# A change to a kernel

A Trainium2 kernel in raw Bass for eight cores. Each change is traced through the code before it is run; then its result is given, and at the end why.

## The inputs

From the reference program:

~~~python
D_MODEL = 1024
BATCH = 32
SEQ = 256
DEPTH = 1
DEC_BATCH = 8
DEC_SEQ = 1024
PAST_LEN = 512
GRID_W = 64
N_HEADS = 8
HEAD_DIM = D_MODEL // (2 * N_HEADS)
ATTN_W = N_HEADS * 2 * HEAD_DIM
POOL_GROUPS = 4
POOL_WINDOWS = (2, 4, 8, 16)
POOL_W = D_MODEL // 2
POOL_GROUP_W = POOL_W // POOL_GROUPS
N_BRANCHES = 2
IN_W = 3 * ATTN_W + POOL_W + N_BRANCHES * D_MODEL
ROPE_THETA = 10000.0
ROPE_AXIS_DIM = HEAD_DIM // 2
ROPE_PAIRS = ROPE_AXIS_DIM // 2
Q_BLOCK = 128
N_GROUPS = 4
EXPERTS_PER_GROUP = 4
N_EXPERTS = N_GROUPS * EXPERTS_PER_GROUP
TOP_K_IN_GROUP = 2
D_EXPERT = D_MODEL // 2
ADA_CHUNKS = 6
EPS = 1e-6
kernel_name = 'hybrid_diffattn_pool_hmoe_prefix_step'
def setup_inputs(seed: int = 0) -> dict:
    key = jax.random.key(seed)
    ks = jax.random.split(key, 32)
    def nrm(k, shape, s):
        return jax.random.normal(k, shape, jnp.float32) * s
    def gain(k, shape):
        return 1.0 + nrm(k, shape, 0.02)
    D = D_MODEL
    return {
        'x_prompt': nrm(ks[0], (BATCH, SEQ, D), 1.0),
        'x_sample': nrm(ks[1], (DEC_BATCH, DEC_SEQ, D), 1.0),
        'c': nrm(ks[2], (DEC_BATCH, D), 1.0),
        'cache_k': nrm(ks[3], (DEC_BATCH, DEPTH, PAST_LEN, N_HEADS, 2 * HEAD_DIM), 1.0),
        'cache_v': nrm(ks[4], (DEC_BATCH, DEPTH, PAST_LEN, N_HEADS, 2 * HEAD_DIM), 1.0),
        'c_ctx': nrm(ks[5], (D,), 1.0),
        'w_ada': nrm(ks[6], (DEPTH, D, ADA_CHUNKS * D), 0.5 * D ** -0.5),
        'b_ada': nrm(ks[7], (DEPTH, ADA_CHUNKS * D), 0.02),
        'norm1_g': gain(ks[8], (DEPTH, D)),
        'w_in': nrm(ks[9], (DEPTH, D, IN_W), D ** -0.5),
        'b_gate': nrm(ks[10], (DEPTH, N_BRANCHES * D), 0.02),
        'q_norm_g': gain(ks[11], (DEPTH, HEAD_DIM)),
        'k_norm_g': gain(ks[12], (DEPTH, HEAD_DIM)),
        'lambda_q1': nrm(ks[13], (DEPTH, HEAD_DIM), 0.1),
        'lambda_k1': nrm(ks[14], (DEPTH, HEAD_DIM), 0.1),
        'lambda_q2': nrm(ks[15], (DEPTH, HEAD_DIM), 0.1),
        'lambda_k2': nrm(ks[16], (DEPTH, HEAD_DIM), 0.1),
        'subln_g': gain(ks[17], (DEPTH, 2 * HEAD_DIM)),
        'pool_w': nrm(ks[18], (DEPTH, POOL_GROUPS, POOL_GROUP_W, POOL_GROUP_W), POOL_GROUP_W ** -0.5),
        'pool_scale': gain(ks[19], (DEPTH, POOL_W)),
        'w_br_attn': nrm(ks[20], (DEPTH, ATTN_W, D), ATTN_W ** -0.5),
        'w_br_pool': nrm(ks[21], (DEPTH, POOL_W, D), POOL_W ** -0.5),
        'w_out': nrm(ks[22], (DEPTH, D, D), D ** -0.5),
        'norm2_g': gain(ks[23], (DEPTH, D)),
        'router_group_w': nrm(ks[24], (DEPTH, D, N_GROUPS), D ** -0.5),
        'router_group_b': nrm(ks[25], (DEPTH, N_GROUPS), 0.01),
        'router_expert_w': nrm(ks[26], (DEPTH, D, N_EXPERTS), D ** -0.5),
        'router_expert_b': nrm(ks[27], (DEPTH, N_EXPERTS), 0.01),
        'expert_w_gate': nrm(ks[28], (DEPTH, N_EXPERTS, D, D_EXPERT), D ** -0.5),
        'expert_w_up': nrm(ks[29], (DEPTH, N_EXPERTS, D, D_EXPERT), D ** -0.5),
        'expert_w_down': nrm(ks[30], (DEPTH, N_EXPERTS, D_EXPERT, D), D_EXPERT ** -0.5),
    }
~~~

## The kernel

This version passes the check below. Parts that the changes do not touch are left out, as marked.

~~~python
import numpy as np
import concourse.bass as bass
import concourse.mybir as mybir
from concourse.bass_utils import run_bass_kernel_spmd
F32 = mybir.dt.float32
BF16 = mybir.dt.bfloat16
I32 = mybir.dt.int32
U32 = mybir.dt.uint32
AF = mybir.ActivationFunctionType
ALU = mybir.AluOpType
AX = mybir.AxisListType
EPS = 1e-6
NCORES = 8
LAMBDA_INIT = 0.8 - 0.6 * 1.0
BIG = 1.0e9
ISZ = {F32: 4, BF16: 2, I32: 4, U32: 4}
ENGS = ['sp', 'act', 'pool', 'dve', 'pe']
class Sched:
# ... lines 19 to 25 left out
        self.region = None
# ... lines 27 to 50 left out
        for st, cnt in free:
# ... lines 52 to 59 left out
    def add(self, eng, fn, ins=(), outs=(), kin=(), kout=(), dma=None, after=()):
# ... lines 61 to 96 left out
        self.ops.append(dict(eng=eng, fns=fns, deps=deps, dma=dma, reg=self.region))
        return idx
    def load_regs(self, eng, names, ap, row):
        def fn(e):
            ins = None
            for i, nm in enumerate(names):
                r = e.alloc_register("%s_%s" % (eng, nm))
                ins = e.reg_load(r, ap[0:1, i:i + 1])
                self.regs[(eng, nm)] = r
            return ins
        self.add(eng, fn, [row], ())
    def mm(self, out, lhsT, rhs, start, stop, skip=False):
        if skip:
            return self.add('pe', lambda e: e.matmul(out, lhsT, rhs, start=start, stop=stop, skip_group_check=True),
                            [lhsT, rhs], [out])
        return self.add('pe', lambda e: e.matmul(out, lhsT, rhs, start=start, stop=stop), [lhsT, rhs], [out])
    def tr(self, out, in_, ident):
        return self.add('pe', lambda e: e.transpose(out, in_, ident), [in_, ident], [out])
    def act(self, out, in_, func, bias=None, scale=None, accum_out=None):
        kw = {}
        ins = [in_]
        outs = [out]
        if bias is not None:
            kw['bias'] = bias
            if not isinstance(bias, float):
                ins.append(bias)
        if scale is not None:
            kw['scale'] = scale
            if not isinstance(scale, float):
                ins.append(scale)
        if accum_out is not None:
            kw['accum_out'] = accum_out
            outs.append(accum_out)
        return self.add('act', lambda e: e.activation(out, in_, func, **kw), ins, outs)
    def tt(self, eng, out, in0, in1, op):
        return self.add(eng, lambda e: e.tensor_tensor(out, in0, in1, op), [in0, in1], [out])
    def ts(self, eng, out, in0, s1, s2, op0, op1):
        ins = [in0] + [s for s in (s1, s2) if s is not None and not isinstance(s, float)]
        if op1 is None:
            return self.add(eng, lambda e: e.tensor_scalar(out, in0, s1, None, op0), ins, [out])
        return self.add(eng, lambda e: e.tensor_scalar(out, in0, s1, s2, op0, op1), ins, [out])
    def stt(self, out, in0, scalar, in1, op0, op1):
        ins = [in0, in1] + ([] if isinstance(scalar, float) else [scalar])
        return self.add('dve', lambda e: e.scalar_tensor_tensor(out, in0, scalar, in1, op0, op1), ins, [out])
    def red(self, out, in_, op):
        return self.add('dve', lambda e: e.tensor_reduce(out, in_, AX.X, op), [in_], [out])
    def recip(self, out, in_):
        return self.add('dve', lambda e: e.reciprocal(out, in_), [in_], [out])
    def cp(self, eng, out, in_):
        if eng == 'act':
            return self.add('act', lambda e: e.copy(out, in_), [in_], [out])
        return self.add(eng, lambda e: e.tensor_copy(out, in_), [in_], [out])
    def memset(self, eng, ap, val):
        return self.add(eng, lambda e: e.memset(ap, val), (), [ap])
    def dma(self, q, out, in_, key, slow=False, kin=(), kout=()):
        if slow:
            return self.add(q, lambda e: e.dma_start(out=out, in_=in_, allow_slow_non_contiguous=True),
                            [in_], [out], kin, kout, dma=key)
        return self.add(q, lambda e: e.dma_start(out=out, in_=in_), [in_], [out], kin, kout, dma=key)
    def emit(self, final_wait_eng='sp'):
# ... lines 157 to 176 left out
        eng_sem = {e: nc.alloc_semaphore(name='sem_' + e) for e in ENGS}
# ... lines 178 to 199 left out
        def emit_op(eng, i, v, waited):
# ... lines 201 to 207 left out
            for num in sorted(need):
                s, val = need[num]
                if waited.get(num, 0) < val:
# ... lines 211 to 218 left out
        def run_stream(ename, eng):
# ... lines 220 to 257 left out
            if ename == final_wait_eng:
                for s, v in finals:
                    if waited.get(s.num, 0) < v:
# ... lines 261 to 280 left out
        self.S = S
# ... lines 282 to 299 left out
    def acquire(self):
        j = self.next_acq
        assert j < self.next_dma, "weight ring deadlock: unit %d not yet issued" % j
        self.next_acq += 1
        return self.views(j), j
    def release(self, j):
        self.rel.add(j)
        self.pump()
def build_program():
    nc = bass.Bass("TRN2", target_bir_lowering=False)
    def din(name, shape):
        return nc.dram_tensor(name, list(shape), F32, kind="ExternalInput").ap()
    def dout(name, shape):
        return nc.dram_tensor(name, list(shape), F32, kind="ExternalOutput").ap()
# ... lines 314 to 326 left out
    ew_down = din("ew_down", (16, 512, 1024))
    ident_d = din("ident", (128, 128))
# ... lines 329 to 331 left out
    def dscr(name, shape, dt):
        return nc.dram_tensor(name, list(shape), dt, kind="Internal").ap()
# ... lines 334 to 340 stand in the diff
    nv = dout("nv", (1024, 1024))
    S = Sched(nc)
    def A(name, shape, dt, gran=None):
        h = nc.alloc_sbuf_tensor(name, shape, dt)
        S.track(h, int(np.prod(shape[1:])) * ISZ[dt], gran)
        return h
    ring = A("ring", [128, 5, 4096], BF16)
    hT = A("hT", [128, 8, 1024], BF16, 32)
    X1 = A("X1", [128, 8192], F32)
    x1 = X1[:].rearrange("p (t d) -> p t d", t=8)
# ... lines 351 to 354 left out
    mrgT = accb[:, 8192:16384].rearrange("p (h t) -> p h t", h=8)
    mrg_f = ACC[:, 4096:8192]
    KR = A("KR", [128, 8 * 1536], BF16)
    kT = KR[:].rearrange("p (h t) -> p h t", h=8)
    mixT = A("mixT", [128, 4, 1024], BF16)
    PL = A("PL", [128, 4096], F32)
    PLb = PL[:].bitcast(BF16)
    xst = [A("xst%d" % i, [128, 1024], F32) for i in range(2)]
    xn = [A("xn%d" % i, [128, 1024], BF16) for i in range(2)]
    ident = A("identb", [128, 128], BF16)
# ... lines 365 to 369 left out
    modT2 = A("modT2", [128, 48, 2], F32)
    a1T2 = A("a1T2", [128, 8, 2], F32)
    a2T2 = A("a2T2", [128, 8, 2], F32)
    g1b = A("g1b", [128, 1024], F32)
    g2b = A("g2b", [128, 1024], F32)
    CPA = A("cpka", [128, 72], F32)
    CPB = A("cpkb", [128, 1808], F32, 4)
# ... lines 377 to 386 left out
    n2gT, bgT, pscT, rb_b, rtab, dtab = cpb(8), cpb(16), cpb(4), cpb(20), cpb(64), cpb(96)
    poolw = A("poolw", [128, 4, 128], BF16)
    rw = A("rw", [128, 8, 20], BF16)
    ss = A("ss", [128, 8], F32)
    rstd = A("rstd", [128, 8], F32)
    ss8 = A("ss8", [128, 2, 8], F32)
    rs8 = A("rs8", [128, 2, 8, 1], F32)
    ss8c = A("ss8c", [128, 2, 8], F32)
# ... lines 395 to 404 stand in the diff
    trib = A("trib", [128, 128], BF16)
    onesb = A("onesb", [128, 128], BF16)
    cnt = A("cnt", [128, 16], F32)
    cnti = A("cnti", [128, 20], I32)
    dmy = A("dmy", [128, 64], F32)
# ... lines 410 to 412 left out
    PSALL = nc.alloc_psum_tensor("psall", [128, 4096], F32)
    S.track(PSALL, 16384, 2048)
    PSALLb = PSALL[:].bitcast(BF16)
    PS = [PSALL[:, i * 512:(i + 1) * 512] for i in range(8)]
    PSb = [PSALLb[:, i * 1024:(i + 1) * 1024] for i in range(8)]
    def cols(w, c0, n, kc, off=0):
# ... lines 419 to 436 left out
    W = WRing(S, ring, units)
    def xload(p):
        for tile in range(8):
            S.dma('sp', x1[:, tile, :], x[p * 1024 + tile * 128: p * 1024 + (tile + 1) * 128, :], ('xl', tile))
    def cload(dst, src, key, q='sp', slow=False):
        S.dma(q, dst, src, key, slow=slow)
# ... lines 443 to 453 left out
    hb8 = KR[:, 0:8320].rearrange("p (t c) -> p t c", t=8)
    hb8i = KR[:].bitcast(I32)[:, 0:4160].rearrange("p (t c) -> p t c", t=8)
    hbx = KR[:].bitcast(F32)[:, 0:4160].rearrange("p (t c) -> p t c", t=8)[:, :, 512:520]
# ... lines 457 to 467 left out
    def ada_cols(u, bank=7):
        (wv,), wj = W.acquire()
        m2 = PS[bank][:, 0:96].rearrange("p (c j) -> p c j", j=2)
# ... lines 471 to 479 left out
        for kc in range(8):
            S.mm(PS[banks[0]][:, 0:512], screp1[:, kc, :], wv[:, kc, :], kc == 0, kc == 7)
        for kc in range(8):
# ... lines 483 to 493 left out
    def late_consts():
# ... lines 495 to 498 left out
        lt = lam_t[:].rearrange("p (a d) -> p a d", a=2)
        S.tt('dve', lt, lb[:, :, 0, :], lb[:, :, 1, :], ALU.mult)
        S.red(lam_s[:, 0:2], lt, ALU.add)
        S.act(lam_s[:, 2:4], lam_s[:, 0:2], AF.Exp)
        S.tt('dve', lam_s[:, 4:5], lam_s[:, 2:3], lam_s[:, 3:4], ALU.subtract)
        S.ts('dve', lam_s[:, 5:6], lam_s[:, 4:5], LAMBDA_INIT, -1.0, ALU.add, ALU.mult)
# ... lines 505 to 530 stand in the diff
            for c in range(8):
                bv = PSb[banks[c // 2]].rearrange("p (c t) -> p c t", c=2)
                dst = hT[:, c, blk * 512:(blk + 1) * 512]
                if c % 2 == 0:
# ... lines 535 to 546 stand in the diff
            for jt in range(4):
                S.dma('pool', mixT[:, jt, :], ck[jt * 128:(jt + 1) * 128, :], ('ckl', jt))
                S.dma('pool', vtok[:, 8 + jt, :, 0:128],
# ... lines 550 to 633 left out
                    S.dma('sp', nk[tile * 128:(tile + 1) * 128, hc * 512:(hc + 1) * 512], zk, ('nk', n % 6))
# ... lines 635 to 657 left out
        for s_ in range(NQK + 3):
# ... lines 659 to 684 left out
                    S.dma('sp', nv[tile * 128:(tile + 1) * 128, ci * 512:(ci + 1) * 512], vst[tile], ('nv', tile))
# ... lines 686 to 688 left out
        Pb = PL[:, 0:1088]
        Ab = PL[:, 1088:2176]
        Bb = PL[:, 2176:3264]
        pooled = PL[:, 3264:3776].bitcast(BF16)
        tmpb = PL[:, 3776:3776 + 32]
        S.memset('dve', Pb, 0.0)
        def v3(buf):
# ... lines 696 to 702 stand in the diff
            hw = w_ // 2
            for blk in range(2):
                bank = 4 + blk
                for kc in range(8):
                    S.mm(PS[bank][:, 0:512], up[:, kc, g * 128:(g + 1) * 128], hT[:, kc, blk * 512:(blk + 1) * 512],
                         kc == 0, kc == 7)
# ... lines 709 to 753 left out
        def at_A(n):
            qb, h, jp, j0 = items[n]
            sp_ = n % 2
            for jj in range(2):
                j = j0 + jj
                for i in range(2):
# ... lines 760 to 766 stand in the diff
                o = ostA[:, qb % 2, qt]
                tile = qb * 2 + qt
                if p == 0:
                    S.act(sqo.rearrange("p (h e) -> p h e", h=8), o, AF.Square)
                else:
                    S.tt('dve', sqo.rearrange("p (h e) -> p h e", h=8), o, o, ALU.mult)
                S.red(ss8c[:, qt, :], sqo.rearrange("p (h e) -> p h e", h=8), ALU.add)
# ... lines 774 to 778 left out
                def T_on(bank, qt=qt, tile=tile):
                    bv = PSb[bank].rearrange("p (h t) -> p h t", h=8)
# ... lines 781 to 814 left out
        for s_ in range(NI + 3):
# ... lines 816 to 819 left out
            if 0 <= s_ - 3 < NI:
                at_C(s_ - 3)
            if 0 <= s_ - 2 < NI and items[s_ - 2][1:3] == TSLOT:
# ... lines 823 to 825 left out
                        pending_T.pop(0)(b_)
        bks = [4, 5]
# ... lines 828 to 833 stand in the diff
        t1s = [PL[:, 1536 + i * 1024:2048 + i * 1024] for i in range(2)]
        wtmp = [PL[:, 3072 + i * 512: 3584 + i * 512] for i in range(2)]
        it = 0
        for ng in range(4):
            (ug0, ug1), ugj = W.acquire()
            (ua, ubp), uaj = W.acquire()
            for blk in range(2):
                tsl = slice(blk * 512, (blk + 1) * 512)
                for cc in range(2):
                    c = 2 * ng + cc
                    b0 = (it % 2) * 4
                    s2 = it % 2
# ... lines 846 to 851 left out
                    for fc in range(4):
                        S.mm(PS[b0 + 3][:, 0:512], ubp[:, fc, csl], mixT[:, fc, tsl], fc == 0, fc == 3)
                    for kc in range(8):
                        S.mm(PS[b0 + 2][:, 0:512], ua[:, kc, csl], qT[:, kc, tsl], kc == 0, kc == 7)
                    S.act(sg0[s2], PS[b0][:, 0:512], AF.Sigmoid, bias=bgT[:, c:c + 1])
                    S.act(sg1[s2], PS[b0 + 1][:, 0:512], AF.Sigmoid, bias=bgT[:, 8 + c:9 + c])
                    S.tt('dve', t1s[s2], PS[b0 + 3][:, 0:512], sg1[s2], ALU.mult)
                    S.tt('dve', t0s[s2], PS[b0 + 2][:, 0:512], sg0[s2], ALU.mult)
# ... lines 860 to 987 stand in the diff
    EW = [[ringflat[:, m * 4096 + 4096:(m + 2) * 4096] for m in range(3)],
          [accb[:, 0:4096], accb[:, 4096:8192], mixf],
          [accb[:, 8192:12288], accb[:, 12288:16384], ringflat[:, 16384:20480]],
          [X1b_[:, m * 4096:(m + 1) * 4096] for m in range(3)],
          [KR[:, m * 4096:(m + 1) * 4096] for m in range(3)]]
    NB = 5
    wmats = (ew_gate, ew_up, ew_down)
    ORD = [4 * g + k for k in range(4) for g in range(4)]
    def conv(i, m, after):
        e = ORD[i]
        dst = ewb[i - NB, m]
        if m < 2:
            src = wmats[m][e].rearrange("k n -> (k n)").rearrange("(p c) -> p c", p=128).rearrange("p (h c) -> p h c", h=2)
            dst = dst.rearrange("p (h c) -> p h c", h=2)
        else:
# ... lines 1003 to 1030 stand in the diff
        NT = (2, 3, 4)
        def vary(eng, make, n, full, small, ins, outs, kin=(), kout=(), dma=None):
            if S.region[0] == 'tail':
                return S.add(eng, make(full), ins, outs, kin, kout, dma=dma)
            fns = []
            for nt in NT:
                x = full if n < nt else small
                fns.append(None if x is None else make(x))
            return S.add(eng, fns, ins, outs, kin, kout, dma=dma)
        def addv(eng, fns, ins, outs):
            return S.add(eng, fns[-1] if S.region[0] == 'tail' else fns, ins, outs)
        class Src:
            pass
        def main_src(i):
            e = ORD[i]
            s = Src()
            s.e = e
# ... lines 1048 to 1054 stand in the diff
            s.i = i
            s.tag = 'm'
            g, k = e // 4, e % 4
            s.ykin = ykeys + ([('yg', g, k - 1, j) for j in range(4)] if k > 0 else [])
            s.ykout = [('yg', g, k, j) for j in range(4)]
# ... lines 1060 to 1136 stand in the diff
                        l0 = hid[:, f, 0:128]
                        def mk(x, o_=o_, lt=lt, l0=l0, rh=rh, f=f):
                            if x:
                                return lambda e: e.matmul(o_, lt, rh, start=f == 0, stop=f == 3)
                            return lambda e: e.matmul(o_[:, 0:2], l0, rh[:, 0:2], start=True, stop=True)
                        vary('pe', mk, j, 1, 0 if f == 3 else None, [lt, rh], [o_])
                    def mky(n, yb=yb, nh=nh, o_=o_, sc=sc):
                        ysl = yb[:, nh * 512:nh * 512 + n]
                        return lambda e: e.scalar_tensor_tensor(ysl, o_[:, 0:n], wcol[:, sc:sc + 1], ysl, ALU.mult, ALU.mult)
                    ysl = yb[:, nh * 512:(nh + 1) * 512]
                    vary('dve', mky, j, 512, 2, [o_, wcol[:, sc:sc + 1], ysl], [ysl])
                def mks(n, yb=yb, sc=sc):
                    return lambda e: e.indirect_dma_start(
# ... lines 1150 to 1169 stand in the diff
        off = [0]
        def ra(n):
            v = TF[:, off[0]:off[0] + n]
            off[0] += n
            assert off[0] <= 4096
# ... lines 1175 to 1179 left out
        NBK = 7
        eidx = rtab[:, 16:32]
        oc = ra(48).rearrange("p (e q) -> p e q", e=16)
# ... lines 1183 to 1200 left out
        for dst, src in ((cE, cnt[:]), (oE, ovb)):
            S.tt('dve', cm, oh, b3(src, [128, NBK, 16]), ALU.mult)
            S.red(dst, cm, ALU.add)
        r0 = ra(NBK)
# ... lines 1205 to 1235 left out
        def gather(dst, src, idx, kin, key, touched=None):
            S.add('pool', lambda e: e.indirect_dma_start(
                out=dst, out_offset=None, in_=src,
                in_offset=bass.IndirectOffsetOnAxis(ap=idx.bitcast(U32), axis=0)), [idx], [dst if touched is None else touched],
                kin, dma=key)
        prev = [('yg', g, 3, j) for g in range(4) for j in range(4)]
        for b_ in range(NBK):
            s = Src()
            s.main = False
# ... lines 1245 to 1250 stand in the diff
            s.eid = et[:, b_:b_ + 1]
            s.tag = 't'
# ... lines 1253 to 1255 left out
            s.region = TR
            for m in range(2):
                for h in range(2):
                    gather(s.w[m][:, h * 2048:(h + 1) * 2048], wsrc[m], wii[:, 2 * b_ + h:2 * b_ + h + 1], (), ('tw', m), s.w[m])
            for k in range(4):
# ... lines 1261 to 1271 stand in the diff
    moe()
    S.emit()
# ... lines 1274 to 1301 left out
    nc, S = _CACHE['p']
    cos, sin_f, rcb, eye = _consts()
    part = np.arange(128, dtype=np.float32)[:, None]
    dtab = np.zeros((128, 96), np.float32)
# ... lines 1306 to 1309 left out
    rtab = np.concatenate([512.0 * np.arange(1, 17), np.arange(16), 2048.0 * np.arange(16), np.arange(16)])
# ... lines 1311 to 1350 left out
~~~

## The check

Each version is built for the chip and then run in the instruction-level simulator with its race detector on. The run must end, and the outputs must be finite and agree with the reference within bounds. A version can fail by a data race, a semaphore race, a deadlock, NaN or inf, wrong values, a read of memory that it has not written, or a refusal by the build. The simulator fills memory that was never written with NaN and refuses most reads of bytes that still belong to an earlier tile.

## Change 1, to the kernel above

~~~diff
--- before.py
+++ after.py
@@ -334,7 +334,7 @@
     modrows = dscr("modrows", [2, 2, 1024], F32)
     g1row = dscr("g1row", [1, 1024], F32)
     g2row = dscr("g2row", [2, 1024], F32)
-    ewb = dscr("ewb", [11, 3, 128, 4096], BF16)
+    ewb = dscr("ewb", [8, 3, 128, 4096], BF16)
     h2slot = dscr("h2slot", [16 * 2048, 520], I32)
     y = dout("y", (4096, 1024))
     nk = dout("nk", (1024, 1024))
@@ -395,10 +395,6 @@
     rs8c = A("rs8c", [128, 2, 8, 1], F32)
     rz = A("rz", [128, 2, 2, 2, 1], F32)
     r2n = A("r2n", [128, 2, 2, 1], F32)
-    O1g = A("O1g", [128, 8, 16], F32)
-    O2g = A("O2g", [128, 8, 16], F32)
-    W1g = A("W1g", [128, 8, 1], F32)
-    W2g = A("W2g", [128, 8, 1], F32)
     Mb = A("Mb", [128, 16, 16], BF16)
     MBX = A("MBX", [128, 17, 16], BF16)
     s12i = A("s12i", [128, 2, 2, 8], I32)
@@ -505,26 +501,18 @@
     def rms_stat(t0, n):
         S.act(rstd[:, t0:t0 + n], ss[:, t0:t0 + n], AF.Ln, bias=EPS, scale=1.0 / 1024.0)
         S.act(rstd[:, t0:t0 + n], rstd[:, t0:t0 + n], AF.Exp, scale=-0.5)
-    def norm_T(p, second, aT, shT):
+    def norm_T(aT, shT):
         for blk in range(2):
             banks = [4 * blk + i for i in range(4)]
-            grp = 2 if second else 4
             for t in range(4):
                 tile = blk * 4 + t
-                if t % grp == 0:
-                    for t2 in range(grp):
+                if t == 0:
+                    for t2 in range(4):
                         S.act(KR[:, 8320 + (t2 % 2) * 1024:8320 + (t2 % 2 + 1) * 1024], x1[:, tile + t2, :], AF.Square,
                               accum_out=ss[:, tile + t2:tile + t2 + 1])
-                    rms_stat(tile, grp)
-                xs = x1[:, tile, :]
+                    rms_stat(tile, 4)
                 sl = tile % 2
-                S.ts('dve', xn[sl][:], xs, rstd[:, tile:tile + 1], None, ALU.mult, None)
-                if second:
-                    tmp = PL[:, sl * 1024:(sl + 1) * 1024]
-                    S.tt('pool', tmp, xs, g1b[:], ALU.mult)
-                    S.stt(hb8[:, tile, 0:1024], tmp, rstd[:, tile:tile + 1], xst[0][:], ALU.mult, ALU.add)
-                    S.dma('sp', y[p * 1024 + tile * 128: p * 1024 + (tile + 1) * 128, :], xs, ('x1o', tile),
-                          kout=[('y', p, tile)])
+                S.ts('dve', xn[sl][:], x1[:, tile, :], rstd[:, tile:tile + 1], None, ALU.mult, None)
                 for c in range(8):
                     bv = PSb[banks[c // 2]].rearrange("p (c t) -> p c t", c=2)
                     S.tr(bv[:, c % 2, t * 128:(t + 1) * 128], xn[sl][:, c * 128:(c + 1) * 128], ident[:])
@@ -535,12 +523,160 @@
                     S.act(dst, bv[:, c % 2, :], AF.Identity, bias=shT[:, c:c + 1], scale=aT[:, c:c + 1])
                 else:
                     S.ts('dve', dst, bv[:, c % 2, :], aT[:, c:c + 1], shT[:, c:c + 1], ALU.mult, ALU.add)
+    def bc(ap, shape):
+        return ap.rearrange("p (o n) -> p o n", o=1).to_broadcast(shape)
+    def router(p, hf):
+        R_ = PL[:, 2048:3072]
+        at_ = [0]
+        tl = slice(4 * hf, 4 * hf + 4)
+        T0 = p * 8 + 4 * hf
+        def rb_(n):
+            v = R_[:, at_[0]:at_[0] + 4 * n].rearrange("p (t n) -> p t n", t=4)
+            at_[0] += 4 * n
+            assert at_[0] <= 1024
+            return v
+        lgp = PS[6][:, 0:256].rearrange("p (t n) -> p t n", t=8)[:, tl, 0:20]
+        lg = rb_(20)
+        S.tt('dve', lg, lgp, bc(rb_b, [128, 4, 20]), ALU.add)
+        gl = lg[:, :, 0:4]
+        el = lg[:, :, 4:20]
+        gmax = rb_(1)
+        S.red(gmax[:, :, 0], gl, ALU.max)
+        ge = rb_(4)
+        S.tt('dve', ge, gl, gmax.to_broadcast([128, 4, 4]), ALU.subtract)
+        eg = rb_(4)
+        S.act(eg, ge, AF.Exp)
+        pen = rb_(4)
+        S.ts('dve', pen, ge, 0.0, None, ALU.is_ge, None)
+        S.ts('dve', pen, pen, -1.0, BIG, ALU.add, ALU.mult)
+        msk = rb_(16)
+        pen4 = pen.rearrange("p t (g o) -> p t g o", o=1).to_broadcast([128, 4, 4, 4])
+        S.tt('dve', msk.rearrange("p t (g e) -> p t g e", g=4), el.rearrange("p t (g e) -> p t g e", g=4), pen4, ALU.add)
+        m1 = rb_(1)
+        S.red(m1[:, :, 0], msk, ALU.max)
+        o1 = rb_(16)
+        S.tt('dve', o1, msk, m1.to_broadcast([128, 4, 16]), ALU.is_ge)
+        msk2 = rb_(16)
+        S.stt(msk2, o1, -BIG, msk, ALU.mult, ALU.add)
+        m2 = rb_(1)
+        S.red(m2[:, :, 0], msk2, ALU.max)
+        o2 = rb_(16)
+        S.tt('dve', o2, msk2, m2.to_broadcast([128, 4, 16]), ALU.is_ge)
+        e21 = rb_(1)
+        S.tt('dve', e21, m2, m1, ALU.subtract)
+        S.act(e21, e21, AF.Exp)
+        S.tt('dve', Mb[:, T0:T0 + 4, :], o1, o2, ALU.add)
+        for T in range(T0, T0 + 4):
+            S.tt('dve', MBX[:, T + 1, :], MBX[:, T, :], Mb[:, T, :], ALU.add)
+        rankp = PS[7][:, 0:64]
+        S.mm(rankp, trib[:], Mb[:, T0:T0 + 4, :], True, False)
+        S.mm(rankp, onesb[:], MBX[:, T0:T0 + 4, :], False, True)
+        if p == 1 and hf == 1:
+            S.mm(PS[7][:, 64:80], onesb[:], MBX[:, 16, :], True, True)
+        gsum = rb_(1)
+        S.red(gsum[:, :, 0], eg, ALU.add)
+        gw = rb_(1)
+        S.recip(gw, gsum)
+        den = rb_(1)
+        S.ts('dve', den, e21, 1.0, None, ALU.add, None)
+        S.recip(den, den)
+        W1g, W2g = rb_(1), rb_(1)
+        S.tt('dve', W1g, den, gw, ALU.mult)
+        S.tt('dve', W2g, W1g, e21, ALU.mult)
+        hx = hbx[:, tl, :]
+        S.cp('dve', hx[:, :, 3:4], W2g)
+        S.tt('dve', hx[:, :, 2:3], W1g, W2g, ALU.subtract)
+        S.cp('dve', hx[:, :, 0:1], dtab[:, 68 + T0:72 + T0].rearrange("p (t o) -> p t o", o=1))
+        S.memset('dve', hx[:, :, 1:2], float(p))
+        S.memset('dve', hx[:, :, 5:8], 0.0)
+        e1t = rb_(16)
+        S.tt('dve', e1t, o1, bc(rtab[:, 16:32], [128, 4, 16]), ALU.mult)
+        S.red(hx[:, :, 4], e1t, ALU.add)
+        sl_ = rb_(16)
+        S.tt('dve', sl_, rankp.rearrange("p (t n) -> p t n", t=4), bc(rtab[:, 32:48], [128, 4, 16]), ALU.add)
+        sf = rb_(2).rearrange("p t k -> p (t k)").rearrange("p (k t) -> p k t", k=2)
+        for k, o_ in enumerate((o1, o2)):
+            pr = rb_(16)
+            S.tt('dve', pr, sl_, o_, ALU.mult)
+            S.red(sf[:, k, :], pr, ALU.add)
+        S.cp('dve', s12i[:, p, :, tl], sf)
+        for t in range(4 * hf, 4 * hf + 4):
+            for k in range(2):
+                S.add('pool', (lambda e, t=t, k=k: e.indirect_dma_start(
+                    out=h2slot[:, :], out_offset=bass.IndirectOffsetOnAxis(ap=s12i[:, p, k, t:t + 1].bitcast(U32), axis=0),
+                    in_=hb8i[:, t, :], in_offset=None)),
+                    [s12i[:, p, k, t:t + 1], hb8i[:, t, :]], (), [('zf', e_) for e_ in range(16)], [('h2s', p, t, k)],
+                    dma=('sct', t))
+        if p == 1 and hf == 1:
+            S.cp('dve', cnt[:], PS[7][:, 64:80])
+            S.cp('dve', cnti[:, 0:16], cnt[:])
+            oc = rb_(12)
+            ocf = oc.rearrange("p t n -> p (t n)")
+            S.tt('dve', ocf.rearrange("p (e q) -> p e q", e=16), cnt[:].rearrange("p (n o) -> p n o", o=1).to_broadcast([128, 16, 3]),
+                 bc(rtab[:, 0:3], [128, 16, 3]), ALU.is_gt)
+            nov = rb_(1)[:, 0, :]
+            S.red(nov, ocf, ALU.add)
+            S.cp('dve', cnti[:, 16:17], nov)
+            for en in ENGS:
+                if en != 'sp':
+                    S.load_regs(en, ['c%d' % i for i in range(16)] + ['nov'], cnti, cnti[0:1, 0:17])
+            S.load_regs('sp', ['nov'], cnti[:, 16:17], cnti[0:1, 16:17])
+            d3 = dmy[:].rearrange("p (e j) -> p e j", e=16)
+            S.tt('dve', d3, cnt[:].rearrange("p (n o) -> p n o", o=1).to_broadcast([128, 16, 4]),
+                 bc(dtab[:, 64:68], [128, 16, 4]), ALU.is_le)
+            S.tt('dve', dmy[:], dmy[:], dtab[:, 0:64], ALU.mult)
+    def out_norm2(p, wtmp):
+        uo = [W.acquire() for _ in range(2)]
+        if p == 1:
+            L_static(0)
+            L_static(1)
+        lgp = PS[6][:, 0:256].rearrange("p (t n) -> p t n", t=8)
+        def MM(t):
+            for nh in range(2):
+                bank = (2 * t + nh) % 4
+                (u_,), _ = uo[nh]
+                for kc in range(8):
+                    S.mm(PS[bank][:, 0:512], mrgT[:, kc, t * 128:(t + 1) * 128], u_[:, kc, :], kc == 0, kc == 7)
+                nsl = slice(nh * 512, (nh + 1) * 512)
+                S.tt('dve', wtmp[nh], PS[bank][:, 0:512], g1b[:, nsl], ALU.mult)
+                S.tt('pool' if nh == 0 else 'dve', x1[:, t, nsl], wtmp[nh], x1[:, t, nsl], ALU.add)
+            xs = x1[:, t, :]
+            S.act(KR[:, 8320 + (t % 2) * 1024:8320 + (t % 2 + 1) * 1024], xs, AF.Square, accum_out=ss[:, t:t + 1])
+            rms_stat(t, 1)
+            S.tt('pool', PL[:, (t % 2) * 1024:(t % 2 + 1) * 1024], xs, xst[0][:], ALU.mult)
+            S.dma('sp', y[p * 1024 + t * 128: p * 1024 + (t + 1) * 128, :], xs, ('x1o', t), kout=[('y', p, t)])
+        def TR(t):
+            S.stt(hb8[:, t, 0:1024], PL[:, (t % 2) * 1024:(t % 2 + 1) * 1024], rstd[:, t:t + 1], xst[1][:], ALU.mult, ALU.add)
+            bv = PSb[4 + t % 2].rearrange("p (k s) -> p k s", k=8)
+            for c in range(8):
+                S.tr(bv[:, c, :], hb8[:, t, c * 128:(c + 1) * 128], ident[:])
+            S.cp('act', hT[:, :, t * 128:(t + 1) * 128], bv)
+        def RT(t):
+            for kc in range(8):
+                S.mm(lgp[:, t, 0:20], hT[:, kc, t * 128:(t + 1) * 128], rw[:, kc, :], kc == 0, kc == 7)
+        for s_ in range(10):
+            if s_ < 8:
+                MM(s_)
+            if s_ == 7:
+                for _, j_ in uo:
+                    W.release(j_)
+                if p == 1:
+                    L_static(2)
+            if 0 <= s_ - 1 < 8:
+                TR(s_ - 1)
+            if 0 <= s_ - 2 < 8:
+                RT(s_ - 2)
+            if s_ == 6:
+                router(p, 0)
+        if p == 1:
+            S.dma('sp', g1b[:], g2row[1:2, :].to_broadcast([128, 1024]), 'g1b', kin=[('g2row', 1, 0), ('g2row', 1, 512)])
+        router(p, 1)
     def run_pass(p):
         nseq, L = (4, 256) if p == 0 else (1, 1024)
         if p == 1:
             xload(1)
             S.dma('sp', g1b[:], g1row[0:1, :].to_broadcast([128, 1024]), 'g1b', kin=[('g1row', 0), ('g1row', 512)])
-        norm_T(p, False, a1T2[:, :, p], modT2[:, 0:8, p])
+        norm_T(a1T2[:, :, p], modT2[:, 0:8, p])
         if p == 0:
             late_consts()
         else:
@@ -696,7 +832,7 @@
             return buf[:, 0:nseq * Wd].rearrange("p (s l) -> p s l", s=nseq)
         def rg(buf, a, b):
             return v3(buf)[:, :, 8 + a: 8 + b]
-        convs = [(i, m) for i in range(NB, 16) for m in range(3)]
+        convs = [(i, m) for i in range(NB, 13) for m in range(3)]
         (up,), upj = W.acquire()
         for g in range(4):
             w_ = (2, 4, 8, 16)[g]
@@ -760,7 +896,7 @@
                     S.mm(PS[2 * sp_ + i][:, jj * 256:(jj + 1) * 256], kT[i * 64:(i + 1) * 64, h, j * 128:(j + 1) * 128],
                          qT[i * 64:(i + 1) * 64, h, qb * 256:(qb + 1) * 256], True, True)
             ix = S.act(PT[n % 3], PSALL[:, 2 * sp_ * 512:(2 * sp_ + 2) * 512], AF.Exp)
-            if p == 1 and n % 6 == 2 and convs:
+            if p == 1 and n % 9 == 2 and convs:
                 conv(*convs.pop(0), after=[ix])
         def subln(qb):
             for qt in range(2):
@@ -828,6 +964,9 @@
         while pending_T:
             pending_T.pop(0)(bks.pop(0))
         xload(p)
+        mrk = [('modrows', j, k) for j in range(2) for k in range(2)]
+        for k in range(2):
+            S.dma('sp', xst[k][:], modrows[p, k:k + 1, :].to_broadcast([128, 1024]), ('xst', k), kin=mrk)
         sg0 = [PLb[:, i * 512:(i + 1) * 512] for i in range(2)]
         sg1 = [PLb[:, 1024 + i * 512: 1536 + i * 512] for i in range(2)]
         t0s = [PL[:, 1024 + i * 1024:1536 + i * 1024] for i in range(2)]
@@ -860,128 +999,7 @@
                     S.tt('pool', mrgT[:, c, tsl], t0s[s2], t1s[s2], ALU.add)
             W.release(ugj)
             W.release(uaj)
-        uo = [W.acquire() for _ in range(2)]
-        if p == 1:
-            L_static(0)
-            L_static(1)
-        it = 0
-        for tile in range(8):
-            sl = tile % 2
-            for nh in range(2):
-                bank = it % 4
-                s2 = it % 2
-                it += 1
-                (u_,), _ = uo[nh]
-                for kc in range(8):
-                    S.mm(PS[bank][:, 0:512], mrgT[:, kc, tile * 128:(tile + 1) * 128], u_[:, kc, :], kc == 0, kc == 7)
-                nsl = slice(nh * 512, (nh + 1) * 512)
-                S.tt('dve', wtmp[s2], PS[bank][:, 0:512], g1b[:, nsl], ALU.mult)
-                S.tt('pool', x1[:, tile, nsl], wtmp[s2], x1[:, tile, nsl], ALU.add)
-        for _, j_ in uo:
-            W.release(j_)
-        if p == 1:
-            L_static(2)
-        mrk = [('modrows', j, k) for j in range(2) for k in range(2)]
-        S.dma('sp', g1b[:], modrows[p, 0:1, :].to_broadcast([128, 1024]), 'g1b', kin=mrk)
-        S.dma('sp', xst[0][:], modrows[p, 1:2, :].to_broadcast([128, 1024]), ('xst', 0), kin=mrk)
-        norm_T(p, True, a2T2[:, :, p], modT2[:, 24:32, p])
-        if p == 1:
-            L_static(3)
-        lgp = PS[7][:, 0:256].rearrange("p (t n) -> p t n", t=8)
-        for tile in range(8):
-            for kc in range(8):
-                S.mm(lgp[:, tile, 0:20], hT[:, kc, tile * 128:(tile + 1) * 128], rw[:, kc, :], kc == 0, kc == 7)
-        R_ = PL[:, 0:4096]
-        def rbuf(i, n):
-            return R_[:, i * 160: i * 160 + 8 * n].rearrange("p (t n) -> p t n", t=8)
-        lg = rbuf(0, 20)
-        S.tt('dve', lg, lgp[:, :, 0:20], rb_b.rearrange("p (o n) -> p o n", o=1).to_broadcast([128, 8, 20]), ALU.add)
-        gl = lg[:, :, 0:4]
-        el = lg[:, :, 4:20]
-        gmax = rbuf(1, 1)
-        S.red(gmax[:, :, 0], gl, ALU.max)
-        ge = rbuf(2, 4)
-        S.tt('dve', ge, gl, gmax.to_broadcast([128, 8, 4]), ALU.subtract)
-        eg = rbuf(3, 4)
-        S.act(eg, ge, AF.Exp)
-        gsum = rbuf(4, 1)
-        S.red(gsum[:, :, 0], eg, ALU.add)
-        gw = rbuf(5, 1)
-        S.recip(gw, gsum)
-        pen = rbuf(6, 4)
-        S.ts('dve', pen, ge, 0.0, None, ALU.is_ge, None)
-        S.ts('dve', pen, pen, -1.0, BIG, ALU.add, ALU.mult)
-        msk = rbuf(7, 16)
-        pen4 = R_[:, 6 * 160: 6 * 160 + 32].rearrange("p (t g o) -> p t g o", t=8, o=1).to_broadcast([128, 8, 4, 4])
-        S.tt('dve', msk.rearrange("p t (g e) -> p t g e", g=4), el.rearrange("p t (g e) -> p t g e", g=4), pen4, ALU.add)
-        m1 = rbuf(8, 1)
-        S.red(m1[:, :, 0], msk, ALU.max)
-        o1 = rbuf(9, 16)
-        S.tt('dve', o1, msk, m1.to_broadcast([128, 8, 16]), ALU.subtract)
-        S.ts('dve', o1, o1, 0.0, None, ALU.is_ge, None)
-        msk2 = rbuf(10, 16)
-        S.stt(msk2, o1, -BIG, msk, ALU.mult, ALU.add)
-        m2 = rbuf(11, 1)
-        S.red(m2[:, :, 0], msk2, ALU.max)
-        o2 = rbuf(12, 16)
-        S.tt('dve', o2, msk2, m2.to_broadcast([128, 8, 16]), ALU.subtract)
-        S.ts('dve', o2, o2, 0.0, None, ALU.is_ge, None)
-        e21 = rbuf(13, 1)
-        S.tt('dve', e21, m2, m1, ALU.subtract)
-        S.act(e21, e21, AF.Exp)
-        den = rbuf(14, 1)
-        S.ts('dve', den, e21, 1.0, None, ALU.add, None)
-        S.recip(den, den)
-        S.tt('dve', Mb[:, p * 8:(p + 1) * 8, :], o1, o2, ALU.add)
-        for T in range(p * 8, (p + 1) * 8):
-            S.tt('dve', MBX[:, T + 1, :], MBX[:, T, :], Mb[:, T, :], ALU.add)
-        rankp = PS[6][:, 0:128]
-        S.mm(rankp, trib[:], Mb[:, p * 8:(p + 1) * 8, :], True, False)
-        S.mm(rankp, onesb[:], MBX[:, p * 8:(p + 1) * 8, :], False, True)
-        S.tt('dve', W1g[:], den, gw, ALU.mult)
-        S.tt('dve', W2g[:], W1g[:], e21, ALU.mult)
-        S.cp('dve', hbx[:, :, 3:4], W2g[:])
-        S.tt('dve', hbx[:, :, 2:3], W1g[:], W2g[:], ALU.subtract)
-        S.cp('dve', hbx[:, :, 0:1], dtab[:, 68 + 8 * p:76 + 8 * p].rearrange("p (t o) -> p t o", o=1))
-        S.memset('dve', hbx[:, :, 1:2], float(p))
-        S.memset('dve', hbx[:, :, 5:8], 0.0)
-        e1t = rbuf(15, 16)
-        S.tt('dve', e1t, o1, rtab[:, 16:32].rearrange("p (o n) -> p o n", o=1).to_broadcast([128, 8, 16]), ALU.mult)
-        S.red(hbx[:, :, 4], e1t, ALU.add)
-        sl_ = R_[:, 2560:2688].rearrange("p (t n) -> p t n", t=8)
-        S.tt('dve', sl_, rankp.rearrange("p (t n) -> p t n", t=8),
-             rtab[:, 32:48].rearrange("p (o n) -> p o n", o=1).to_broadcast([128, 8, 16]), ALU.add)
-        sf = R_[:, 2944:2960].rearrange("p (k t) -> p k t", k=2)
-        for k, o_ in enumerate((o1, o2)):
-            pr = R_[:, 2688 + 128 * k:2816 + 128 * k].rearrange("p (t n) -> p t n", t=8)
-            S.tt('dve', pr, sl_, o_, ALU.mult)
-            S.red(sf[:, k, :], pr, ALU.add)
-        S.cp('dve', s12i[:, p], sf)
-        for t in range(8):
-            for k in range(2):
-                S.add('pool', (lambda e, t=t, k=k: e.indirect_dma_start(
-                    out=h2slot[:, :], out_offset=bass.IndirectOffsetOnAxis(ap=s12i[:, p, k, t:t + 1].bitcast(U32), axis=0),
-                    in_=hb8i[:, t, :], in_offset=None)),
-                    [s12i[:, p, k, t:t + 1], hb8i[:, t, :]], (), [('zf', e_) for e_ in range(16)], [('h2s', p, t, k)],
-                    dma=('sct', t))
-        if p == 1:
-            cntp = PS[5][:, 0:16]
-            S.mm(cntp, onesb[:], MBX[:, 16, :], True, True)
-            S.cp('dve', cnt[:], cntp)
-            oc = R_[:, 2960:3008].rearrange("p (e q) -> p e q", e=16)
-            S.tt('dve', oc, cnt[:].rearrange("p (n o) -> p n o", o=1).to_broadcast([128, 16, 3]),
-                 rtab[:, 0:3].rearrange("p (o n) -> p o n", o=1).to_broadcast([128, 16, 3]), ALU.is_gt)
-            nov = R_[:, 3008:3009]
-            S.red(nov, R_[:, 2960:3008], ALU.add)
-            S.cp('dve', cnti[:, 0:16], cnt[:])
-            S.cp('dve', cnti[:, 16:17], nov)
-            for en in ENGS:
-                S.load_regs(en, ['c%d' % i for i in range(16)] + ['nov'], cnti, cnti[0:1, 0:17])
-            d3 = dmy[:].rearrange("p (e j) -> p e j", e=16)
-            S.tt('dve', d3, cnt[:].rearrange("p (n o) -> p n o", o=1).to_broadcast([128, 16, 4]),
-                 dtab[:, 64:68].rearrange("p (o n) -> p o n", o=1).to_broadcast([128, 16, 4]), ALU.is_le)
-            S.tt('dve', dmy[:], dmy[:], dtab[:, 0:64], ALU.mult)
-            L_static(4)
+        out_norm2(p, wtmp)
     X1b_ = X1[:].bitcast(BF16)
     ringflat = ring[:].rearrange("p s n -> p (s n)")
     mixf = mixT[:].rearrange("p g t -> p (g t)")
@@ -1003,28 +1021,32 @@
             src = ew_down[e].rearrange("(k p) n -> p k n", p=128)
             dst = dst.rearrange("p (k n) -> p k n", k=4)
         S.add('pool', lambda e_: e_.dma_start(out=dst, in_=src), (), (), (), [('ewb', i, m)], dma=('cv', i), after=after)
-    def L_static(i):
+    def L_cast(i, m, after=()):
         e = ORD[i]
         b = i % NB
-        if i >= NB:
-            for m in range(3):
+        if m < 2:
+            src = wmats[m][e].rearrange("k n -> (k n)").rearrange("(p c) -> p c", p=128).rearrange("p (h c) -> p h c", h=2)
+            dst = EW[b][m].rearrange("p (h c) -> p h c", h=2)
+        else:
+            src = ew_down[e].rearrange("(k p) n -> p k n", p=128)
+            dst = EW[b][2].rearrange("p (k n) -> p k n", k=4)
+        S.add('pool', lambda e_: e_.dma_start(out=dst, in_=src), (), [dst], dma=('ew', b, m), after=after)
+    def L_static(i, after=()):
+        b = i % NB
+        for m in range(3):
+            if i >= NB:
                 S.dma('sp', EW[b][m], ewb[i - NB, m], ('eh', b, m), kin=[('ewb', i, m_) for m_ in range(3)])
-            return
-        for m in range(2):
-            src = wmats[m][e].rearrange("k n -> (k n)").rearrange("(p c) -> p c", p=128)
-            S.dma('pool', EW[b][m].rearrange("p (h c) -> p h c", h=2), src.rearrange("p (h c) -> p h c", h=2), ('ew', b, m))
-        S.dma('pool', EW[b][2].rearrange("p (k n) -> p k n", k=4),
-              ew_down[e].rearrange("(k p) n -> p k n", p=128), ('ew', b, 2))
+            else:
+                L_cast(i, m, after)
     def moe():
         hTf = hT[:].rearrange("p c t -> p (c t)")
         HS = [hTf[:, i * 1040:(i + 1) * 1040] for i in range(7)]
         HI = [hTf.bitcast(I32)[:, i * 520:(i + 1) * 520] for i in range(7)]
         HX = [hTf.bitcast(F32)[:, i * 520 + 512:i * 520 + 520] for i in range(7)]
-        hsT = ringflat[:, 0:4096].rearrange("p (k s) -> p k s", k=8)
+        hsTs = [ringflat[:, 0:4096].rearrange("p (k s) -> p k s", k=8), X1b_[:, 12288:16384].rearrange("p (k s) -> p k s", k=8)]
         hid = xst[0][:].bitcast(BF16).rearrange("p (f s) -> p f s", f=4)
         sil = [xn[0][:, i * 512:(i + 1) * 512] for i in range(2)]
-        Yst = [PL[:, i * 1024:(i + 1) * 1024] for i in range(4)] + [X1[:, 6144:7168], X1[:, 7168:8192], xst[1][:]]
-        S.dma('sp', g1b[:], g2row[1:2, :].to_broadcast([128, 1024]), 'g1b', kin=[('g2row', 1, 0), ('g2row', 1, 512)])
+        Yst = [PL[:, i * 1024:(i + 1) * 1024] for i in range(4)] + [xst[1][:], CPB[:, 0:1024]]
         S.tt('dve', g1b[:], g1b[:], g2b[:], ALU.subtract)
         h2keys = [('h2s', p_, t_, k_) for p_ in range(2) for t_ in range(8) for k_ in range(2)]
         ykeys = [('y', p_, t_) for p_ in range(2) for t_ in range(8)]
@@ -1048,7 +1070,8 @@
             s.main = True
             s.w = EW[i % NB]
             s.hs = [(4 * i + j) % 7 for j in range(4)]
-            s.ys = [(4 * i + j) % 7 for j in range(4)]
+            s.ys = [(4 * i + j) % 6 for j in range(4)]
+            s.hsT = hsTs[i % 2]
             s.sc = [(4 * i + j) % 8 for j in range(4)]
             s.dm = [dmy[:, 4 * e + j:4 * e + j + 1] for j in range(4)]
             s.eid = float(e)
@@ -1060,77 +1083,58 @@
             s.region = ('exp', 'c%d' % e, (256, 384))
             return s
         def hs_load(s):
-            S.region = s.region
+            ix = None
             for j in range(4):
                 b = s.hs[j]
                 r0 = s.e * 2048 + j * 128
-                def mk(n, b=b, r0=r0):
-                    return lambda e: e.dma_start(out=HI[b][0:n, :], in_=h2slot[r0:r0 + n, :])
-                vary('sp', mk, j, 128, 8, (), [HS[b]], kin=h2keys, dma=('hs', b))
-            S.region = None
-        def T1(s):
-            S.region = s.region
-            for j in range(4):
-                hb = s.hs[j]
-                bv = PSb[4 + j % 2].rearrange("p (k s) -> p k s", k=8)
-                g3 = HS[hb][:, 0:1024].rearrange("s (p k) -> s k p", k=8)
-                for kc in range(8):
-                    o_, i_ = bv[:, kc, :], g3[:, kc, :]
-                    vary('pe', lambda x, o_=o_, i_=i_: (lambda e: e.transpose(o_, i_, ident[:])), j, 1,
-                         1 if kc == 7 else None, [i_, ident[:]], [o_])
-                def mkc(x, j=j, bv=bv):
-                    if x:
-                        return lambda e: e.copy(hsT[:, :, j * 128:(j + 1) * 128], bv)
-                    return lambda e: e.copy(hsT[:, 7, j * 128:j * 128 + 2], bv[:, 7, 0:2])
-                vary('act', mkc, j, 1, 0, [bv], [hsT[:, :, j * 128:(j + 1) * 128]])
+                ix = S.dma('sp', HI[b], h2slot[r0:r0 + 128, :], ('hs', b), kin=h2keys)
+            return ix
+        def T1(s, j):
+            hb = s.hs[j]
+            bv = PSb[4].rearrange("p (k s) -> p k s", k=8)
+            g3 = HS[hb][:, 0:1024].rearrange("s (p k) -> s k p", k=8)
+            for kc in range(8):
+                S.tr(bv[:, kc, :], g3[:, kc, :], ident[:])
+            S.cp('act', s.hsT[:, :, j * 128:(j + 1) * 128], bv)
+        def extras(s):
             for j in range(4):
                 hx = HX[s.hs[j]]
                 sc = s.sc[j]
                 eo, wo = effi[:, sc:sc + 1], wcol[:, sc:sc + 1]
                 if s.main:
-                    dm = s.dm[j]
-                    def mke(x, eo=eo, hx=hx, dm=dm):
-                        if x:
-                            return lambda e: e.tensor_tensor(eo, hx[:, 0:1], dm, ALU.add)
-                        return lambda e: e.tensor_copy(eo, dm)
-                    vary('dve', mke, j, 1, 0, [hx[:, 0:1], dm], [eo])
+                    S.tt('dve', eo, hx[:, 0:1], s.dm[j], ALU.add)
                 else:
                     S.stt(eo, hx[:, 0:1], s.valid[j], s.dm[j], ALU.mult, ALU.add)
                 S.ts('dve', wo, hx[:, 4:5], s.eid, hx[:, 2:3], ALU.is_equal, ALU.mult)
                 S.tt('dve', wo, wo, hx[:, 3:4], ALU.add)
                 S.cp('dve', pfc[:, sc:sc + 1], hx[:, 1:2])
-            S.region = None
         def g2sel(s, j):
             yb = Yst[s.ys[j]]
             pf = pfc[:, s.sc[j]:s.sc[j] + 1]
             def mk(n):
                 return lambda e: e.scalar_tensor_tensor(yb[:, 0:n], g1b[:, 0:n], pf, g2b[:, 0:n], ALU.mult, ALU.add)
             vary('dve', mk, j, 1024, 2, [g1b[:], pf, g2b[:]], [yb])
-        def A_(s):
-            S.region = s.region
+        def A_(s, f):
             wg, wu, wd = s.w
-            for f in range(4):
-                for m, (wm, bank) in enumerate(((wg, f % 2), (wu, 2 + f % 2))):
-                    for kc in range(8):
-                        lt = wm[:, kc * 512 + f * 128:kc * 512 + (f + 1) * 128]
-                        addv('pe', [(lambda e, nt=nt, lt=lt, kc=kc, bank=bank: e.matmul(
-                            PS[bank][:, 0:128 * nt], lt, hsT[:, kc, 0:128 * nt], start=kc == 0, stop=kc == 7)) for nt in NT],
-                            [lt, hsT[:, kc, :]], [PS[bank][:, 0:512]])
-                addv('act', [(lambda e, nt=nt, f=f: e.activation(sil[f % 2][:, 0:128 * nt], PS[f % 2][:, 0:128 * nt], AF.Silu))
-                              for nt in NT], [PS[f % 2][:, 0:512]], [sil[f % 2]])
-                addv('dve', [(lambda e, nt=nt, f=f: e.tensor_tensor(hid[:, f, 0:128 * nt], PS[2 + f % 2][:, 0:128 * nt],
-                                                                     sil[f % 2][:, 0:128 * nt], ALU.mult))
-                              for nt in NT], [PS[2 + f % 2][:, 0:512], sil[f % 2]], [hid if f == 0 else hid[:, f, :]])
-                g2sel(s, f)
-            S.region = None
-        def D_(s):
-            S.region = s.region
+            hsT = s.hsT
+            for m, (wm, bank) in enumerate(((wg, f % 2), (wu, 2 + f % 2))):
+                for kc in range(8):
+                    lt = wm[:, kc * 512 + f * 128:kc * 512 + (f + 1) * 128]
+                    addv('pe', [(lambda e, nt=nt, lt=lt, kc=kc, bank=bank: e.matmul(
+                        PS[bank][:, 0:128 * nt], lt, hsT[:, kc, 0:128 * nt], start=kc == 0, stop=kc == 7)) for nt in NT],
+                        [lt, hsT[:, kc, :]], [PS[bank][:, 0:512]])
+            addv('act', [(lambda e, nt=nt: e.activation(sil[f % 2][:, 0:128 * nt], PS[f % 2][:, 0:128 * nt], AF.Silu))
+                         for nt in NT], [PS[f % 2][:, 0:512]], [sil[f % 2]])
+            addv('dve', [(lambda e, nt=nt: e.tensor_tensor(hid[:, f, 0:128 * nt], PS[2 + f % 2][:, 0:128 * nt],
+                                                           sil[f % 2][:, 0:128 * nt], ALU.mult))
+                         for nt in NT], [PS[2 + f % 2][:, 0:512], sil[f % 2]], [hid if f == 0 else hid[:, f, :]])
+        def D_(s, js):
             wd = s.w[2]
-            for j in range(4):
+            for j in js:
                 yb = Yst[s.ys[j]]
                 sc = s.sc[j]
                 for nh in range(2):
-                    o_ = PS[6 + nh][:, 0:512]
+                    o_ = PS[5 + (2 * j + nh) % 3][:, 0:512]
                     for f in range(4):
                         lt = hid[:, f, j * 128:(j + 1) * 128]
                         rh = wd[:, f * 1024 + nh * 512:f * 1024 + (nh + 1) * 512]
@@ -1150,20 +1154,40 @@
                         out=y[:, :], out_offset=bass.IndirectOffsetOnAxis(ap=effi[0:n, sc:sc + 1].bitcast(U32), axis=0),
                         in_=yb[0:n, :], in_offset=None, compute_op=ALU.add)
                 vary('pool', mks, j, 128, 8, [effi[:, sc:sc + 1], yb], (), s.ykin, [s.ykout[j]], dma=('ys', s.tag, s.ys[j]))
+        srcs = [main_src(i) for i in range(16)]
+        ix = hs_load(srcs[0])
+        for j in range(4):
+            T1(srcs[0], j)
+        extras(srcs[0])
+        hs_load(srcs[1])
+        L_static(3, [ix])
+        L_static(4, [ix])
+        LATE = {}
+        for i in range(13, 16):
+            for m in range(3):
+                LATE.setdefault(i - NB + m, []).append((i, m))
+        for i in range(16):
+            s = srcs[i]
+            nx = srcs[i + 1] if i + 1 < 16 else None
+            S.region = s.region
+            for f in range(4):
+                A_(s, f)
+                g2sel(s, f)
+                if nx is not None and f >= 1:
+                    T1(nx, f - 1)
+            D_(s, (0,))
+            if nx is not None:
+                T1(nx, 3)
+            D_(s, (1, 2, 3))
+            if nx is not None:
+                extras(nx)
             S.region = None
-        srcs = [main_src(i) for i in range(16)]
-        hs_load(srcs[0])
-        T1(srcs[0])
-        hs_load(srcs[1])
-        for i in range(16):
-            A_(srcs[i])
-            if i + 1 < 16:
-                T1(srcs[i + 1])
             if i + 2 < 16:
                 hs_load(srcs[i + 2])
-            D_(srcs[i])
-            if i + NB < 16:
+            if i + NB < 13:
                 L_static(i + NB)
+            for i2, m in LATE.get(i, []):
+                L_cast(i2, m)
         TR = ('tail', 'nov', (0,))
         S.region = TR
         TF = X1[:, 0:4096]
@@ -1245,6 +1269,7 @@
             s.w = EW[b_ % 2]
             s.hs = [0, 1, 2, 3]
             s.ys = [(4 * b_ + j) % 4 for j in range(4)]
+            s.hsT = hsTs[0]
             s.sc = [(4 * b_ + j) % 8 for j in range(4)]
             s.valid = [vld[:, 4 * b_ + j:4 * b_ + j + 1] for j in range(4)]
             s.dm = [dmt[:, 4 * b_ + j:4 * b_ + j + 1] for j in range(4)]
@@ -1261,11 +1286,13 @@
                 gather(s.w[2][:, k * 1024:(k + 1) * 1024], wsrc[2], wdi[:, 4 * b_ + k:4 * b_ + k + 1], (), ('tw', 2), s.w[2])
             for j in range(4):
                 gather(HI[s.hs[j]], h2slot[:, :], ridx[:, 4 * b_ + j:4 * b_ + j + 1], h2keys, ('th', s.hs[j]))
-            T1(s)
-            S.region = TR
-            A_(s)
-            D_(s)
-            S.region = TR
+            for j in range(4):
+                T1(s, j)
+            extras(s)
+            for f in range(4):
+                A_(s, f)
+                g2sel(s, f)
+            D_(s, (0, 1, 2, 3))
         S.region = None
     run_pass(0)
     run_pass(1)
~~~

### Trace

1. Hunks in order.
- `ewb` shrinks from 11 to 8 experts.
- SBUF tensors `O1g`, `O2g`, `W1g`, `W2g` go.
- `norm_T` loses its `second` path.
- New `router(p, hf)`: scratch `PL[:, 2048:3072]`, banks 6 and 7, `hbx`, `s12i`, `h2slot`, `cnt`, registers (`sp` gets only `nov`).
- New `out_norm2`: banks 0-3 (`MM`), 4-5 (`TR`), 6 (`RT`); `xst[0]`, `xst[1]`, `g1b`, `hb8`, `hT`.
- `convs` covers i = 5..12, fired at `n % 9 == 2`.
- `modrows` rows go into `xst[0]`, `xst[1]` after `xload(p)`.
- The old projection, norm and router block goes.
- `L_cast`, `L_static(i, after)`.
- `moe`: two `hsTs`, six `Yst` with `CPB[:, 0:1024]`; `hs_load` unconditional; `T1` on bank 4; `D_` on banks 5-7; new expert loop with `LATE`; tail adapted.

2. Conversions. There are now 8 × 3 = 24, before 33. `NI` is left out; with `qb` 0..3, 8 heads and 12 key tiles taken in pairs it is about 192. Then `n % 6 == 2` gave 32 slots, one fewer than 33. Two readings fit: the item count is larger, or lines left out drain the list. With `n % 9 == 2` over 192 items, n = 2, 11, ..., 191 gives 22 slots, two short of 24. The old shortfall under the same count points to a drain, since a missing `ewb[10, 2]` would have fed NaN to expert 15 in the passing version. The deciding lines are left out; the question stays open. Indices: `ewb[i - NB]` runs 0..7, and `L_static(i + NB)` under `i + NB < 13` reads i = 5..12 only.

3. Router scratch, in units per tile: lg 20, gmax 1, ge 4, eg 4, pen 4, msk 16, m1 1, o1 16, msk2 16, m2 1, o2 16, e21 1 = 100; gsum, gw, den, W1g, W2g = 105; e1t 16, sl_ 16, sf 2, pr 32 = 171; oc 12, nov 1 = 184. 184 × 4 = 736 ≤ 1024. `MM` uses `PL[0:2048]`, `wtmp` is `PL[3072:4096]`, so nothing overlaps.

4. Timing of `router(p, 0)` at `s_ == 6`: MM(6), TR(5), RT(4) were added. It needs RT(0..3), added at s_ = 2..5, and `hb8` tiles 0..3 from TR at s_ = 1..4. `router(p, 1)` follows RT(7) at s_ = 9. `MBX[:, T+1]` chains T = 0..3, 4..7, 8..11, 12..15; the count matmul reads `MBX[:, 16]` after T = 15. `dtab[:, 68 + T0:72 + T0]` ends at 84, as before.

5. PSUM flags. The Trainium skill, page "PSUM — Partial Sum Buffer", states that a first matmul clears bits over the bank, not data. RT(t) opens with `kc == 0` and closes its group before RT(t+1), so earlier columns of bank 6 keep their values. In bank 7 the `rankp` group ends before the `64:80` matmul starts; `sl_` reads data that stays. Bank collisions: `S.track(PSALL, 16384, 2048)` tracks per bank, so RT(5) follows the DVE read of `lgp`, and `sl_` follows the count matmul.

6. Router input. `TR` computes `hb8 = (x·xst[0])·rstd + xst[1]`; the old code had `modrows[p,0]` in `g1b` and `modrows[p,1]` in `xst[0]`, the same rows now in `xst[0]`, `xst[1]`. The transposed `hb8` chunk c gives features c·128+p, the layout `rw[:, kc]` met before. `g1b` still holds the gate during `MM`; its reload with `g2row[1]` is added after MM(7). `PL[(t%2)]`: MM(t) writes one slot, TR(t-1) reads the other in the same step, before MM(t+1) rewrites it. The Square scratch `KR[8320:10368]` lies past `hb8`. Whether `xst` is live in the gate loop lies in lines 846-851, left out; the printed lines there do not name it.

7. Does the early `hT` write hit live data? The gate matmuls precede `out_norm2`, which reads `mrgT`. `L_static(0)` fills ring slots 1-3 and `L_static(1)` fills `accb[0:8192]` and `mixf`, at the old positions. `L_static(2)` overwrites `mrgT` and slot 4 after MM(7) and the releases. `L_static(3)`, into `X1`, and `L_static(4)`, into `KR`, come after both routers; their `[dst]` is tracked against the `y` stores and the scatters of `hb8i`. `hsTs[1]` is `X1b_[12288:16384]`, beyond `EW[3]`, and it left `Yst`.

8. `HS` slots. Source 0 takes 0,1,2,3; source 1 takes 4,5,6,0, loaded after `extras(srcs[0])`. At i = 0, T1 and `extras` of source 1 precede `hs_load(srcs[2])` into 1,2,3,4. At i = 13, source 15 takes 4,5,6,0 after `extras(srcs[14])`. Loads are now full 128 rows of `h2slot` rows e·2048..+512; the old full variant read the same rows, and the `('zf', e_)` keys belong to a fill whose extent is left out. Rows past the count multiply only within their own matmul row, and `dm` redirects them.

9. `sc` slots alternate 0-3 and 4-7, so `extras(nx)` never overwrites `wcol` of `s`. `hsT` alternates with `i % 2`: A_(s, f) reads one, T1(nx) writes the other through bank 4, which `D_` (banks 5,6,7,5,6,7,5,6) and `A_` (0-3) avoid. For unused tiles old `mke` copied `dm`; now `hx + dm` is formed, equal to what partly filled tiles already did, given a zero fill.

10. `Yst` modulo 6: i = 0 takes 0-3, i = 1 takes 4,5,0,1, i = 15 takes 0-3. `g2sel` declares `[yb]` as output and the scatter declares it as input. Is `CPB[:, 0:1024]` still needed? `CPB` has 1808 columns; the printed tail `n2gT ... dtab` takes 8+16+4+20+64+96 = 208, handed out after lines 377-386. If the allocation is sequential and fills the tensor, `rtab` and `dtab` start at 1648 and 1712, above 1024, and the tail's reads survive. The allocator is left out.

11. `LATE`: expert 13 (b = 3, last used by 8) loads m = 0,1,2 after i = 8, 9, 10; expert 14 (b = 4, used by 9) after 9, 10, 11; expert 15 (b = 0, used by 10) after 10, 11, 12. Each load follows the buffer's last reader and precedes its use. The casting DMAs sit on `pool`, which the Trainium skill, page "DMA: Bandwidth & Descriptors", requires. Keys `('ew', b, m)` recur with the same destination, tracked as an output.

12. Regions. T1(nx) and `extras(nx)` are single-function ops inside `s.region`, as the old `S.ts('dve', wo, ...)` was. No `sp` op falls in an `exp` region now, matching the dropped `c%d` registers; `hs_load` and `L_static` run with `S.region = None`. The tail keeps `TR`, since `A_`, `D_`, `T1` no longer reset it. New `pool` operands are SBUF only; each DVE op has at most one PSUM input.

13. Weighing. No printed line gives a certain fault. Open: the conversion count (step 2, NaN if no drain exists), the `h2slot` fill extent (step 8), `CPB[:, 0:1024]` (step 10). The riskiest new printed access is bank 6, read by `router(p, 0)` between RT(4) and RT(5), closed by `S.track(PSALL, 16384, 2048)`. The forecast is a pass.

Verdict before the run: it passes the check (chance of passing: 66 in 100).

### Result

The version passed the check. It also gave the right result on a Trainium2 chip.

## Why change 1 passed

A near version read memory that it had not written, or went out of bounds:

~~~text
RuntimeError: Attempt to read data for sbuf tensor KR (id: 10) accessed memory that's partially uninitialized
~~~

From that version to this one:

~~~diff
--- before.py
+++ after.py
@@ -589,4 +589,5 @@
         S.cp('dve', hx[:, :, 0:1], dtab[:, 68 + T0:72 + T0].rearrange("p (t o) -> p t o", o=1))
         S.memset('dve', hx[:, :, 1:2], float(p))
+        S.memset('dve', hx[:, :, 5:8], 0.0)
         e1t = rb_(16)
         S.tt('dve', e1t, o1, bc(rtab[:, 16:32], [128, 4, 16]), ALU.mult)
~~~

The version holds at the row scatter in `router`: `in_=hb8i[:, t, :]` reads all 520 words of a `KR` row. `TR` writes words 0 to 511 through `hb8[:, t, 0:1024]`. The eight words of `hbx` need their own writers: `hx[:, :, 0:1]`, `1:2`, `2:3`, `3:4` and `hx[:, :, 4]` cover five, and `S.memset('dve', hx[:, :, 5:8], 0.0)` covers the last three. The old block had the same memset on `hbx`; the rewrite kept it per half.

The rule comes from the message and the check: every byte that a whole-row DMA reads from SBUF must have been written, whether or not its value is used. The near version lacks only that memset, and the simulator refused a read of `KR` as "partially uninitialized". The message names no instruction; the reader is likely the first scatter of pass 0. For tile 0 the three words are bf16 columns 1034 to 1039 of `KR`, head 0 of `kT`. That range likely holds cached keys, filled in pass 1 only (lines left out). The Square scratch starts at 8320 and does not cover it.

The printed `extras` reads only columns 0 to 4 of `HX`, so the gap likely would not alter results on a chip; not run. This version gave the right result on the chip.

The trace in hindsight. The order in step 11 holds, but it calls positions 13, 14 and 15 of `ORD` experts; `ORD` puts experts 7, 11 and 15 there. Steps 3 to 12 carried the forecast, and their counts recompute: 736 columns, `rtab` at 1648. No step checked who writes each word of `hb8i[:, t, :]` before the scatter, so the memset on `hx[:, :, 5:8]` went unnamed; step 13 ranked bank 6 as riskiest instead. Step 2 guessed `NI` and a drain. Steps 5, 7 and 10 leaned on left-out tracker code, step 6 on the gate loop, steps 8 and 9 on the `h2slot` fill, step 10 on the `cpb` allocator. The result settles, for these inputs, that the conversions, the fill and `CPB[:, 0:1024]` caused no fault.

To carry over. When code that packs a row for a whole-row DMA is rewritten or split, list every column of the source access pattern, padding included, and find the write that covers each before the DMA.
